# A change to a kernel

A Trainium2 kernel in raw Bass. Each change is traced through the code before it is run; then its result is given, and at the end why.

## The inputs

From the reference program:

~~~python
D_MODEL = 2048
BATCH = 1
SEQ = 256
DEPTH = 1
CHUNK = 64
Q_BLOCK = 128
ROPE_THETA = 500000.0
ROPE_FRACTION = 4
NORM_EPS = 1e-6
ATTN_HEAD_DIM = 128
ATTN_WIDTH = D_MODEL // 2
ATTN_HEADS = ATTN_WIDTH // ATTN_HEAD_DIM
ATTN_KV_HEADS = max(1, ATTN_HEADS // 4)
KV_WIDTH = ATTN_KV_HEADS * ATTN_HEAD_DIM
IDX_HEADS = 8
IDX_HEAD_DIM = 64
TOPK_MAX = 256
RWKV_HEAD_DIM = 64
RWKV_WIDTH = D_MODEL - ATTN_WIDTH
RWKV_HEADS = RWKV_WIDTH // RWKV_HEAD_DIM
DECAY_LORA = 64
ICLR_LORA = 64
GATE_LORA = 64
GN_EPS = 64e-5
MIX_WIDTH = ATTN_WIDTH + RWKV_WIDTH
D_FF = 5632
PROJ_SPLITS = (ATTN_WIDTH, KV_WIDTH, KV_WIDTH,
               IDX_HEADS * IDX_HEAD_DIM, IDX_HEAD_DIM, IDX_HEADS,
               RWKV_WIDTH, RWKV_WIDTH, RWKV_WIDTH,
               DECAY_LORA, ICLR_LORA, GATE_LORA)
PROJ_WIDTH = sum(PROJ_SPLITS)
kernel_name = 'hymba_dsa_rwkv7_macaron_block'
~~~

The reference program's inputs, by name, type and shape:

~~~text
x: float32 [1, 256, 2048]
ffn1_norm: float32 [1, 2048]
ffn1_w_gate: float32 [1, 2048, 5632]
ffn1_w_up: float32 [1, 2048, 5632]
ffn1_w_down: float32 [1, 5632, 2048]
mix_norm: float32 [1, 2048]
w_in: float32 [1, 2048, 5384]
w_out: float32 [1, 2048, 2048]
rwkv_mu_r: float32 [1, 1024]
rwkv_mu_k: float32 [1, 1024]
rwkv_mu_v: float32 [1, 1024]
rwkv_mu_w: float32 [1, 64]
rwkv_mu_a: float32 [1, 64]
rwkv_mu_g: float32 [1, 64]
rwkv_w0: float32 [1, 1024]
rwkv_w2: float32 [1, 64, 1024]
rwkv_a0: float32 [1, 1024]
rwkv_a2: float32 [1, 64, 1024]
rwkv_g2: float32 [1, 64, 1024]
rwkv_k_k: float32 [1, 1024]
rwkv_k_a: float32 [1, 1024]
rwkv_r_k: float32 [1, 16, 64]
rwkv_gn_gain: float32 [1, 1024]
rwkv_gn_bias: float32 [1, 1024]
ffn2_norm: float32 [1, 2048]
ffn2_w_gate: float32 [1, 2048, 5632]
ffn2_w_up: float32 [1, 2048, 5632]
ffn2_w_down: float32 [1, 5632, 2048]
final_norm: float32 [2048]
~~~

## The kernel

This version passes the check below. Parts that the changes do not touch are left out, as marked.

~~~python
from contextlib import ExitStack
import numpy as np
import concourse.bass as bass
from concourse import mybir
F32 = mybir.dt.float32
F32R = mybir.dt.float32r
ALU = mybir.AluOpType
ACT = mybir.ActivationFunctionType
AX = mybir.AxisListType
P = 128
D = 2048
S = 256
TB = S // P
F = 5632
COLS = 512
KD = D // P
KF = F // P
NORM_EPS = 1e-6
AW = 1024
RW = 1024
NT = RW // P
SLOTS = 4
KT = 2
GD = KD // KT
GF = KF // KT
FC = F // COLS
DC = D // COLS
MIX_GROUPS = 11 * GD + DC * GD
AH = 8
KVW = 256
ATT_SCALE = float(P) ** -0.5
IDX_HEADS = 8
IDX_SCALE = (IDX_HEADS ** -0.5) * (64 ** -0.5)
# ... lines 34 to 42 left out
CONST_WIDTH = 2816
# ... lines 44 to 56 left out
        half = rot // 2
# ... lines 58 to 69 left out
def build(nc, a, out):
    with ExitStack() as ctx:
        address = {}
        def sb(name, shape, dt=F32):
            handle = ctx.enter_context(nc.sbuf_tensor(name, shape, dt))
            address[name] = nc.sbuf_base - 4 * int(np.prod(shape[1:]))
            return handle
        def pb(name, shape):
            return ctx.enter_context(nc.psum_tensor(name, shape, F32))
        def sem(name):
            return ctx.enter_context(nc.semaphore(name))
# ... lines 81 to 84 left out
        xh = sb("xh", [P, KD, S], F32R)
        xl = sb("xl", [P, KD, S], F32R)
        consts = sb("consts", [P, CONST_WIDTH])
        ident = consts[:, 0:128]
# ... lines 89 to 95 left out
        prow = sb("prow", [P, P])
        pcol = sb("pcol", [P, P])
# ... lines 98 to 104 stand in the diff
        arena = sb("arena", [P, 11 * UNIT // 4])
# ... lines 106 to 112 stand in the diff
        ar = at("ar", [P, 2, NT, S], arena, 0)
        kk, r = ar[:, 0, :, :], ar[:, 1, :, :]
        k, v = at("k", [P, NT, S], arena, 2), at("v", [P, NT, S], arena, 3)
        temp = at("temp", [P, 5, S], arena, 7)
        qk = at("qk", [P, 10, S], arena, plus=61 * KB)
        vals = at("vals", [P, TB, S], arena, plus=71 * KB)
        qi = at("qi", [P, 5, S], arena, plus=73 * KB)
        lora = at("lora", [P, 2, S], arena, plus=78 * KB)
# ... lines 121 to 126 stand in the diff
        relu = (at("relu0", [P, IDX_HEADS, P], stage, 0), at("relu1", [P, IDX_HEADS, S], raw, 0))
        prob_t = at("prob_t", [P, TB, AH, P], xl, 1)
# ... lines 129 to 136 left out
        bonus = at("bonus", [P, NT, S], arena, 5)
# ... lines 138 to 164 left out
        psA = pb("psA", [P, TB, COLS])
        psB = pb("psB", [P, TB, COLS])
        psT = pb("psT", [P, 2 * COLS])
        psM = pb("psM", [P, 2 * COLS])
        pA, pB = (ps[:, :, :].rearrange("p b c -> p (b c)") for ps in (psA, psB))
        pT, pM = psT[:, :], psM[:, :]
        PER = 2 * GD
        m0 = FC * PER + DC * GF
        raw_landed = [sem(f"raw_landed{i}") for i in range(SLOTS)]
        hi_ready = sem("hi_ready")
        lo_ready = sem("lo_ready")
        group_used = sem("group_used")
        const_landed = sem("const_landed")
        tables_landed = sem("tables_landed")
        params_turned = sem("params_turned")
        params_ready = sem("params_ready")
        x_landed = [sem(f"x_landed{c}") for c in range(DC)]
# ... lines 182 to 188 stand in the diff
        silu_ready = sem("silu_ready")
        act_ready = sem("act_ready")
        act_turned = sem("act_turned")
        hh_ready = sem("hh_ready")
# ... lines 193 to 199 stand in the diff
        lora_landed = sem("lora_landed")
        round_full = sem("round_full")
        round_read = [sem(f"round_read{i}") for i in range(4)]
        sys_stored = sem("sys_stored")
        sys_landed = sem("sys_landed")
        inv_stored = sem("inv_stored")
        inv_landed = sem("inv_landed")
        multiplied = sem("multiplied")
        substituted = sem("substituted")
        def load_group(sp, src, base, n, per, j, ncol=COLS):
            g = base + j
            slot = g % SLOTS
            if not (isinstance(n, int) and g + n * per < SLOTS):
                sp.wait_ge(hi_ready, n * per + g - SLOTS + 1)
                sp.wait_ge(lo_ready, n * per + g - SLOTS + 1)
            sp.dma_start(raw[:, slot, :, 0:ncol], src).then_inc(raw_landed[slot], 16)
        def split_hi(base, n, per, j, ncol=COLS):
            g = base + j
            slot = g % SLOTS
            extra = 16 * min(max(g // SLOTS + 1 - m0 // SLOTS, 0), GD // SLOTS)
            nc.scalar.wait_ge(raw_landed[slot], n * (16 * per // SLOTS) + 16 * (g // SLOTS + 1) + extra)
            if not (isinstance(n, int) and g + n * per < SLOTS):
                nc.scalar.wait_ge(group_used, n * per + g - SLOTS + 1)
            nc.scalar.copy(whi[:, slot, :, 0:ncol], raw[:, slot, :, 0:ncol]).then_inc(hi_ready, 1)
        def split_lo(base, n, per, j, ncol=COLS):
            g = base + j
            slot = g % SLOTS
            nc.vector.wait_ge(hi_ready, n * per + g + 1)
            if not (isinstance(n, int) and g + n * per < SLOTS):
                nc.vector.wait_ge(group_used, n * per + g - SLOTS + 1)
            nc.vector.tensor_tensor(wlo[:, slot, :, 0:ncol], raw[:, slot, :, 0:ncol],
                                    whi[:, slot, :, 0:ncol].bitcast(F32), ALU.subtract).then_inc(lo_ready, 1)
        def wait_group(base, n, per, j):
            nc.tensor.wait_ge(lo_ready, n * per + base + j + 1)
        def project_tokens(ps, h, l, base, n, per, j, k0, first, last, ncol=COLS):
            wait_group(base, n, per, j)
            slot = (base + j) % SLOTS
            for t in range(KT):
                for tb in range(TB):
                    tok = slice(tb * P, tb * P + P)
                    for p, (lhs, rhs) in enumerate(((h, whi), (h, wlo), (l, whi))):
                        mm = nc.tensor.matmul(ps[:, tb, 0:ncol], lhs[:, k0 + t, tok], rhs[:, slot, t, 0:ncol],
                                              start=(first and t == 0 and p == 0),
                                              stop=(last and t == KT - 1 and p == 2))
            mm.then_inc(group_used, 1)
        def rows(w, k0):
            return w[k0 * P:(k0 + KT) * P, :].rearrange("(t p) n -> p t n", p=P)
        def squares_act(f, c):
            if f == 0:
                nc.scalar.wait_ge(x_landed[c], 16)
            else:
                nc.scalar.wait_ge(x_added, DC * (f - 1) + c + 1)
            for tb in range(TB):
                nc.scalar.activation(silu[:, tb, :], x[:, tb, c * COLS:(c + 1) * COLS], ACT.Square,
# ... lines 254 to 322 stand in the diff
            chunk(0)
# ... lines 324 to 339 stand in the diff
                    .then_inc(hh_ready, 1)
            def chunk(n, first):
                for j in range(PER):
                    if not (first and j < SLOTS):
                        split_hi(base, n, PER, j)
# ... lines 345 to 350 stand in the diff
            with nc.scalar.Fori(2, FC) as n:
                chunk(n, False)
            down = base + FC * PER
            for j in range(SLOTS):
                split_hi(down, 0, 2 * GF, j)
            turned_hi(FC - 1)
            for j in range(SLOTS, DC * GF):
# ... lines 358 to 370 stand in the diff
                                        hh[:, bass.ds(n * 4, 4), :].bitcast(F32), ALU.subtract)\
                    .then_inc(hl_ready, 1)
            def chunk(n, first):
                for j in range(PER):
                    if not (first and j < SLOTS):
# ... lines 376 to 383 stand in the diff
                chunk(n, False)
            down = base + FC * PER
# ... lines 386 to 389 left out
            for c in range(DC):
                for j in range(GF):
                    if c or j >= SLOTS:
# ... lines 393 to 405 stand in the diff
                if not (isinstance(n, int) and n == 0 and f == 0):
                    nc.tensor.wait_ge(hl_ready, n + f * FC)
# ... lines 408 to 412 left out
            def chunk(n, first):
                if not first:
# ... lines 415 to 420 stand in the diff
                    turn(n - 1)
# ... lines 422 to 427 stand in the diff
            down = base + FC * PER
            nc.tensor.wait_ge(silu_ready, (f + 1) * FC)
            nc.tensor.wait_ge(hl_ready, (f + 1) * FC - 1)
            for c in range(DC):
# ... lines 432 to 437 stand in the diff
                        nc.tensor.wait_ge(hl_ready, (f + 1) * FC)
                    project_tokens((psA, psB)[c % 2], hh, hl, down, 0, 0, c * GF + j, j * KT,
                                   j == 0, j == GF - 1)
        FFN_GROUPS = FC * PER + DC * GF
        ki_col, wi_col, rkv_col = 2048, 2112, 2120
        lora_col = rkv_col + 3 * RW
        KI, WI, LORA = 0, 64, 72
        SMALL = LORA + 192
        NCH = 11
        in_col = [None] + [rkv_col + i * COLS for i in (2, 3, 0, 1, 4, 5)] + [AW, AW + 2 * KVW, 0, COLS]
        m0 = FFN_GROUPS
        w0_out = m0 + NCH * GD
# ... lines 450 to 491 left out
            return mm
# ... lines 493 to 500 stand in the diff
            for i, (lo, n) in enumerate(((0, P), (P, P), (2 * P, 64))):
# ... lines 502 to 509 left out
        def win_groups(g0, g1):
            for g in range(g0, g1):
                c, j = g // GD, g % GD
                base = m0 + c * GD
                if c >= 2 and j == 0:
                    nc.tensor.wait_ge(in_read, c - 1)
                wait_group(base, 0, 0, j)
                if c == 7:
                    project_small_tokens(pB, 2 * S, S, 2 * P, 2 * P, base, j, j * KT, j == 0, j == GD - 1)
                    mm = project_channels(pB, (0, 1), base, 0, 0, j, j * KT, j == 0, j == GD - 1)
                else:
                    mm = project_channels((pA, pB)[c % 2], range(4), base, 0, 0, j, j * KT,
                                          j == 0, j == GD - 1)
                mm.then_inc(group_used, 1)
# ... lines 524 to 551 stand in the diff
                     ("idx", 2), ("idx", 3), ("akv", 0), ("akv", 1), ("m1", 0), ("m1", 1), ("m2", 0), ("m2", 1),
# ... lines 553 to 561 left out
        before = {name: sum(pair[other] == pair[name] and number[other] < number[name] for other in number)
                  for name in number}
        def fill(name, i):
            if before[name, i]:
                nc.tensor.wait_ge(round_read[pair[name, i]], before[name, i])
            return PAIRS[pair[name, i]]
        def filled(mm):
            mm.then_inc(round_full, 1)
        def full(eng, name, i):
            eng.wait_ge(round_full, number[name, i] + 1)
            return PAIRS[pair[name, i]]
        def read(ins, name, i):
            ins.then_inc(round_read[pair[name, i]], 1)
        def stored(eng, name, i):
            eng.wait_ge(round_read[pair[name, i]], before[name, i] + 1)
# ... lines 577 to 597 left out
        V, A, T = nc.vector, nc.scalar, nc.tensor
        def tt(out, a0, a1, op):
            return V.tensor_tensor(out, a0, a1, op)
        def vdone(ins, name):
            done(ins, name)
            after(name)
        def vread(ins, name, i):
            read(ins, name, i)
            stored(nc.vector, name, i)
        def adone(ins, name):
            done(ins, name)
            nc.scalar.wait_ge(steps[name], 1)
        def aread(ins, name, i):
            read(ins, name, i)
            stored(nc.scalar, name, i)
# ... lines 613 to 648 left out
        def probabilities_dve(tb):
# ... lines 650 to 652 left out
            vdone(tt(att[tb][:, :, 0:nk], att[tb][:, :, 0:nk],
                     top[tb][:, 2 * AH:3 * AH].unsqueeze(2).to_broadcast([P, AH, nk]), ALU.mult), f"prob{tb}")
# ... lines 655 to 662 stand in the diff
                ps = full(A, "idx", 2 * tb + i)
# ... lines 664 to 667 left out
        def exponentials_act(tb):
            nk = (tb + 1) * P
            need(A, f"max{tb}")
            for h in range(AH):
                last = A.activation(att[tb][:, h, 0:nk], att[tb][:, h, 0:nk], ACT.Exp, bias=top[tb][:, h:h + 1],
                                    accum_out=top[tb][:, AH + h:AH + h + 1])
            adone(last, f"exp{tb}")
        def turned_probabilities_act(tb):
            for i in range(1 + tb):
                ps = full(A, "pt", tb + i)
                if tb and i == 0:
                    full(A, "pv", 0)
# ... lines 680 to 686 stand in the diff
            tok = slice(tb * P, tb * P + P)
# ... lines 688 to 729 left out
        def lerp(arr, t0, n, tag, mus, rows_=P):
# ... lines 731 to 734 left out
            for t in range(n):
                last = V.scalar_tensor_tensor(part[:, t, :], diff[:, t, :], mus(t0 + t), part[:, t, :],
                                              ALU.mult, ALU.add)
            vdone(last, tag)
        def win_dve():
# ... lines 740 to 745 stand in the diff
            lerp(lora, 1, 1, "lora_g", lambda t: pcol2[0:64, 1:2], 64)
            splits(17, 21)
            V.wait_ge(in_read, 2)
# ... lines 749 to 757 left out
            V.wait_ge(in_read, 3)
# ... lines 759 to 770 left out
            vread(V.tensor_scalar(hstat[0:RH, 0, :], ps[0:RH, 0:S], 1e-24, None, ALU.max), "kn", 0)
# ... lines 772 to 794 left out
                vread(tt(kk[:, 4 * i:4 * i + 4, :], kk[:, 4 * i:4 * i + 4, :], tiles(ps), ALU.mult), "kb", i)
# ... lines 796 to 815 left out
            V.wait_ge(in_read, 7)
# ... lines 817 to 820 left out
                vread(tt(bonus[:, 4 * i:4 * i + 4, :], v[:, 4 * i:4 * i + 4, :], tiles(ps), ALU.mult), "bonus", i)
            splits(64, 69)
            V.wait_ge(in_read, 8)
            rope_heads(qk[0:32, 8:10, :], temp[0:32, 0:2, :], "k")
            splits(69, 77)
            V.wait_ge(in_read, 9)
# ... lines 827 to 840 stand in the diff
                    last = A.activation(dst[:, 4 * i + t, :], tiles(ps)[:, t, :], ACT.Sigmoid,
# ... lines 842 to 869 left out
            splits(70, 78)
# ... lines 871 to 877 stand in the diff
        def rwkv_systems():
# ... lines 879 to 888 left out
        def rwkv_dve():
# ... lines 890 to 965 left out
            for i in range(2):
# ... lines 967 to 969 left out
                for t in range(4 * i, 4 * i + 4):
                    last = V.tensor_scalar(y[:, t, :], y[:, t, :], col("gn_gain", t), col("gn_bias", t),
# ... lines 972 to 975 left out
                if i == 0:
                    split_lo(w0_out, 0, 0, 3)
# ... lines 978 to 985 stand in the diff
                ps = full(A, "g", i)
# ... lines 987 to 993 left out
        def rwkv_act():
# ... lines 995 to 1027 left out
            adone(A.activation(hstat[0:RH, 1, :], hstat[0:RH, 0, :], ACT.Sqrt), "gn_root")
            for g in range(2, SLOTS):
# ... lines 1030 to 1036 stand in the diff
                for t in range(4):
                    mm = T.matmul(ps[:, t * S:(t + 1) * S], lhs(4 * i + t), rhs, start=True, stop=True)
# ... lines 1039 to 1059 left out
        def turn_tokens(name, tile_of):
            for i in range(TB):
                ps = fill(name, i)
                for t in range(NT):
                    mm = T.transpose(ps[:, t * P:(t + 1) * P], tile_of(t, i), ident)
# ... lines 1065 to 1071 stand in the diff
            need(T, "tanh")
            channel_rounds("z", lambda t: lora_w[0:64, t * P:(t + 1) * P], lora[0:64, 0, :])
# ... lines 1074 to 1226 left out
        def mix_sp_dmas(eng):
# ... lines 1228 to 1239 left out
            eng.wait_ge(inv_stored, 32)
# ... lines 1241 to 1247 left out
        def out_pe():
# ... lines 1249 to 1251 left out
            for c in range(DC):
                if c >= 2:
                    T.wait_ge(x_added, DC + c - 1)
# ... lines 1255 to 1267 stand in the diff
                xc = x[:, :, c * COLS:(c + 1) * COLS]
                tt(xc, (psA, psB)[c % 2][:, :, :], xc, ALU.add).then_inc(x_added, 1)
            for g in range(SLOTS, DC * GD):
# ... lines 1271 to 1277 stand in the diff
            full(sp, "pt", 2)
            out_load(sp, 0, DC * GD)
# ... lines 1280 to 1302 stand in the diff
            out_pe()
        added_before_down = [0, 2 * DC]
        ffn1, ffn2 = a["ffn1"], a["ffn2"]
        base2 = FFN_GROUPS + MIX_GROUPS
        block = ctx.enter_context(nc.Block())
        @block.sync
        def _(sp):
            xv = a["x"].rearrange("(b p) d -> p b d", p=P)
# ... lines 1311 to 1388 stand in the diff
def launch(nc, args, out):
# ... lines 1390 to 1395 left out
    a["consts"] = nc.inline_tensor(constants(), "constants").ap()
# ... lines 1397 to 1412 left out
~~~

## The check

Each version is built for the chip and then run in the instruction-level simulator with its race detector on. The run must end, and the outputs must be finite and agree with the reference within bounds. A version can fail by a data race, a semaphore race, a deadlock, NaN or inf, wrong values, a read of memory that it has not written, or a refusal by the build. The simulator fills memory that was never written with NaN and refuses most reads of bytes that still belong to an earlier tile.

## Change 1, to the kernel above

~~~diff
--- before.py
+++ after.py
@@ -98,7 +98,8 @@
         prow2 = sb("prow2", [2, P])
         pcol2 = sb("pcol2", [P, 2])
         squares = sb("squares", [P, TB, DC])
-        ss = sb("ss", [P, 6])
+        ss = sb("ss", [P, 4, 4])
+        rstd = ss[:, :, 2:4]
         stage = sb("stage", [P, 2, TB, COLS])
         silu, act = stage[:, 0], stage[:, 1]
         UNIT = NT * S * 4
@@ -106,7 +107,6 @@
         def at(name, shape, where, unit=0, plus=0, dt=F32):
             return nc.alloc_sbuf_tensor_at(name, shape, dt, offset=address[where.name] + unit * UNIT + plus)
         KB = 1024
-        xs = at("xs", [P, TB, D], arena)
         fgain = at("fgain", [P, D], xl)
         hh = at("hh", [P, KF, S], arena, dt=F32R)
         hl = at("hl", [P, KF, S], arena, plus=KF * S * 4, dt=F32R)
@@ -121,6 +121,11 @@
         lora_w = at("lora_w", [P, RW], arena, plus=80 * KB)
         lora_g = at("lora_g", [P, RW], arena, plus=84 * KB)
         small_tok = at("small_tok", [P, TB, 320], arena, 5)
+        mix_hi_at = (at("mix_hi0", [P, NT, S], arena, 0, dt=F32R), at("mix_hi1", [P, NT, S], arena, 1, dt=F32R))
+        mix_lo_at = (at("mix_lo0", [P, NT, S], arena, 6, dt=F32R), at("mix_lo1", [P, NT, S], arena, 4, dt=F32R))
+        rows_of = at("rows_of", [P, TB, P], arena, 10)
+        token_scale = sb("token_scale", [P, S])
+        widx_scale = sb("widx_scale", [P, TB])
         widx = sb("widx", [P, TB, IDX_HEADS])
         att = (at("att0", [P, AH, P], raw, 1, 4 * KB), at("att1", [P, AH, S], raw, 0))
         turned = at("turned", [P, AH, S], raw, 0)
@@ -182,7 +187,9 @@
         square_ready = sem("square_ready")
         norm_step = sem("norm_step")
         root_ready = sem("root_ready")
-        xs_ready = [sem(f"xs_ready{tb}") for tb in range(TB)]
+        first_landed = sem("first_landed")
+        gained = sem("gained")
+        rows_ready = sem("rows_ready")
         xs_turned = sem("xs_turned")
         xh_ready = sem("xh_ready")
         xl_ready = sem("xl_ready")
@@ -193,7 +200,8 @@
         hl_ready = sem("hl_ready")
         x_added = sem("x_added")
         gain_landed = sem("gain_landed")
-        out_ready = sem("out_ready")
+        scaled_act = sem("scaled_act")
+        scaled_dve = sem("scaled_dve")
         out_stored = sem("out_stored")
         in_read = sem("in_read")
         a_rest = sem("a_rest")
@@ -254,69 +262,57 @@
                                      accum_out=squares[:, tb, c:c + 1]).then_inc(square_ready, 1)
                 nc.scalar.wait_ge(square_ready, TB * (DC * f + c) + tb + 1)
         HALF = D // 2
-        def norm_act(f):
-            for c in range(DC):
-                if f == 0 or c == DC - 1:
-                    squares_act(f, c)
+        def root_act(f):
             nc.scalar.wait_ge(norm_step, 3 * f + 2)
-            nc.scalar.activation(ss[:, 2:4], ss[:, 0:2], ACT.Sqrt).then_inc(root_ready, 1)
-            if f < 3:
-                nc.scalar.wait_ge(norm_step, 3 * f + 3)
-                for h in range(2):
-                    nc.scalar.activation(xs[:, 0, h * HALF:(h + 1) * HALF], x[:, 0, h * HALF:(h + 1) * HALF],
-                                         ACT.Copy, scale=ss[:, 4:5]).then_inc(xs_ready[0], 1)
-        def norm_dve(f):
+            nc.scalar.activation(ss[:, f, 0:2], ss[:, f, 0:2], ACT.Sqrt).then_inc(root_ready, 1)
+        def mean_dve(f):
             nc.vector.wait_ge(square_ready, TB * DC * (f + 1))
-            nc.vector.tensor_reduce(ss[:, 0:2], squares[:, :, :], AX.X, ALU.add).then_inc(norm_step, 1)
+            nc.vector.tensor_reduce(ss[:, f, 0:2], squares[:, :, :], AX.X, ALU.add).then_inc(norm_step, 1)
             nc.vector.wait_ge(norm_step, 3 * f + 1)
-            nc.vector.tensor_scalar(ss[:, 0:2], ss[:, 0:2], 1.0 / D, NORM_EPS, ALU.mult, ALU.add)\
+            nc.vector.tensor_scalar(ss[:, f, 0:2], ss[:, f, 0:2], 1.0 / D, NORM_EPS, ALU.mult, ALU.add)\
                 .then_inc(norm_step, 1)
+        def inverse_dve(f):
             nc.vector.wait_ge(root_ready, f + 1)
-            nc.vector.reciprocal(ss[:, 4:6], ss[:, 2:4]).then_inc(norm_step, 1)
-            nc.vector.wait_ge(norm_step, 3 * f + 3)
-            if f < 3:
-                for h in range(2):
-                    nc.vector.tensor_scalar(xs[:, 1, h * HALF:(h + 1) * HALF], x[:, 1, h * HALF:(h + 1) * HALF],
-                                            ss[:, 5:6], None, ALU.mult).then_inc(xs_ready[1], 1)
+            nc.vector.reciprocal(rstd[:, f, :], ss[:, f, 0:2]).then_inc(norm_step, 1)
+        def rstd_ready(eng, f):
+            eng.wait_ge(norm_step, 3 * f + 3)
         QK = 4
-        def turn_norm(f):
-            for q in range(KD // QK):
+        def turn_x(f, c):
+            if f == 0:
+                nc.tensor.wait_ge(x_landed[c], 16)
+            else:
+                nc.tensor.wait_ge(x_added, DC * (f - 1) + c + 1)
+            if c >= 2 or f:
+                nc.tensor.wait_ge(xl_ready, DC * f + c - 1)
+            ps = (psT, psM)[c % 2]
+            for t in range(QK):
                 for tb in range(TB):
-                    nc.tensor.wait_ge(xs_ready[tb], 2 * f + q // 2 + 1)
-                if q >= 2 or f:
-                    nc.tensor.wait_ge(xl_ready, (KD // QK) * f + max(q - 1, 0))
-                ps = (psT, psM)[q % 2]
-                for t in range(QK):
-                    for tb in range(TB):
-                        k = q * QK + t
-                        mm = nc.tensor.transpose(ps[:, t * S + tb * P:t * S + tb * P + P],
-                                                 xs[:, tb, k * P:k * P + P], ident)
-                mm.then_inc(xs_turned, 1)
-        def norm_hi(f):
-            for q in range(KD // QK):
-                nc.scalar.wait_ge(xs_turned, (KD // QK) * f + q + 1)
-                if q == 0:
-                    nc.scalar.wait_ge(params_ready, 1)
-                ps = (psT, psM)[q % 2]
-                for t in range(QK):
-                    k = q * QK + t
-                    g = f * KD + k
-                    mm = nc.scalar.activation(xh[:, k, :], ps[:, t * S:t * S + S], ACT.Copy, scale=pcol[:, g:g + 1])
-                mm.then_inc(xh_ready, 1)
-        def norm_lo(f):
-            for q in range(KD // QK):
-                nc.vector.wait_ge(xh_ready, (KD // QK) * f + q + 1)
-                ps = (psT, psM)[q % 2]
-                for t in range(QK):
-                    k = q * QK + t
-                    g = f * KD + k
-                    mm = nc.vector.scalar_tensor_tensor(xl[:, k, :], ps[:, t * S:t * S + S], pcol[:, g:g + 1],
-                                                        xh[:, k, :].bitcast(F32), ALU.mult, ALU.subtract)
-                mm.then_inc(xl_ready, 1)
+                    k = c * QK + t
+                    mm = nc.tensor.transpose(ps[:, t * S + tb * P:t * S + tb * P + P], x[:, tb, k * P:k * P + P], ident)
+            mm.then_inc(xs_turned, 1)
+        def x_hi(f, c):
+            nc.scalar.wait_ge(xs_turned, DC * f + c + 1)
+            if c == 0:
+                nc.scalar.wait_ge(params_ready, 1 + (f > 0))
+            ps = (psT, psM)[c % 2]
+            for t in range(QK):
+                k = c * QK + t
+                g = f * KD + k
+                mm = nc.scalar.activation(xh[:, k, :], ps[:, t * S:t * S + S], ACT.Copy, scale=pcol[:, g:g + 1])
+            mm.then_inc(xh_ready, 1)
+        def x_lo(f, c):
+            nc.vector.wait_ge(xh_ready, DC * f + c + 1)
+            ps = (psT, psM)[c % 2]
+            for t in range(QK):
+                k = c * QK + t
+                g = f * KD + k
+                mm = nc.vector.scalar_tensor_tensor(xl[:, k, :], ps[:, t * S:t * S + S], pcol[:, g:g + 1],
+                                                    xh[:, k, :].bitcast(F32), ALU.mult, ALU.subtract)
+            mm.then_inc(xl_ready, 1)
         def ffn_load(sp, f, base, w_gate, w_up, w_down):
             def chunk(n):
                 col = n * COLS
-                for j in range(GD):
+                for j in range(SLOTS if f == 0 and isinstance(n, int) else 0, GD):
                     load_group(sp, rows(w_gate, j * KT)[:, :, bass.ds(col, COLS)], base, n, PER, j)
                 for j in range(GD):
                     load_group(sp, rows(w_up, j * KT)[:, :, bass.ds(col, COLS)], base, n, PER, GD + j)
@@ -324,16 +320,24 @@
             with sp.Fori(1, FC) as n:
                 chunk(n)
             down = base + FC * PER
+            if f == 1:
+                sp.wait_ge(group_used, down)
+                sp.dma_start(fgain[:, :], a["final_norm"].rearrange("(o d) -> o d", o=1).to_broadcast([P, D]))\
+                    .then_inc(gain_landed, 16)
             with sp.Fori(0, DC // 2) as m:
                 for j in range(2 * GF):
                     col = (2 * m + j // GF) * COLS
                     load_group(sp, rows(w_down, (j % GF) * KT)[:, :, bass.ds(col, COLS)], down, m, 2 * GF, j)
-        def ffn_act(f, base):
+        def ffn_act(f, base, first_act):
             def silu_gate(n):
                 nc.scalar.wait_ge(group_used, n * PER + (base + GD))
                 if not (isinstance(n, int) and n == 0 and f == 0):
                     nc.scalar.wait_ge(act_ready, n + f * FC)
-                nc.scalar.activation(silu[:, :, :], psA[:, :, :], ACT.Silu).then_inc(silu_ready, 1)
+                if isinstance(n, int) and n == 0:
+                    rstd_ready(nc.scalar, 2 * f)
+                for tb in range(TB):
+                    last = nc.scalar.activation(silu[:, tb, :], psA[:, tb, :], ACT.Silu, scale=rstd[:, 2 * f, tb:tb + 1])
+                last.then_inc(silu_ready, 1)
             def turned_hi(n):
                 nc.scalar.wait_ge(act_turned, n + (f * FC + 1))
                 nc.scalar.copy(hh[:, bass.ds(n * 4, 4), :], psT[:, :].rearrange("p (t s) -> p t s", t=4))\
@@ -345,6 +349,8 @@
                     if j == GD + SLOTS - 1:
                         if not first:
                             turned_hi(n - 1)
+                        else:
+                            first_act()
                         silu_gate(n)
             chunk(0, True)
             chunk(1, False)
@@ -358,13 +364,18 @@
                 split_hi(down, 0, 0, j)
                 if j > GF and j % GF == 2 * SLOTS - 1:
                     squares_act(2 * f + 1, j // GF - 1)
-        def ffn_dve(f, base):
+                if f == 0 and j > GF and j % GF == 3 * SLOTS - 1:
+                    x_hi(1, j // GF - 1)
+        def ffn_dve(f, base, first_dve):
             def gate_up(n):
                 nc.vector.wait_ge(silu_ready, n + (f * FC + 1))
                 nc.vector.wait_ge(group_used, n * PER + (base + PER))
                 if not (isinstance(n, int) and n == 0 and f == 0):
                     nc.vector.wait_ge(act_turned, n + f * FC)
-                nc.vector.tensor_tensor(act[:, :, :], psB[:, :, :], silu[:, :, :], ALU.mult).then_inc(act_ready, 1)
+                for tb in range(TB):
+                    last = nc.vector.scalar_tensor_tensor(act[:, tb, :], psB[:, tb, :], rstd[:, 2 * f, tb:tb + 1],
+                                                          silu[:, tb, :], ALU.mult, ALU.mult)
+                last.then_inc(act_ready, 1)
             def turned_lo(n):
                 nc.vector.wait_ge(hh_ready, n + (f * FC + 1))
                 nc.vector.tensor_tensor(hl[:, bass.ds(n * 4, 4), :], psT[:, :].rearrange("p (t s) -> p t s", t=4),
@@ -376,8 +387,11 @@
                         split_lo(base, n, PER, j)
                     if j == SLOTS - 1 and not first:
                         gate_up(n - 1)
-                    if j == GD + SLOTS - 1 and not first:
-                        turned_lo(n - 1)
+                    if j == GD + SLOTS - 1:
+                        if first:
+                            first_dve()
+                        else:
+                            turned_lo(n - 1)
             chunk(0, True)
             chunk(1, False)
             with nc.vector.Fori(2, FC) as n:
@@ -393,13 +407,31 @@
                         split_lo(down, 0, 0, c * GF + j)
                     if c and j == SLOTS - 1:
                         add_down(f, down, c - 1)
-            add_down(f, down, DC - 1)
+                    if f == 0 and c and j == 3 * SLOTS - 1:
+                        x_lo(1, c - 1)
+                    if f == 1 and c and j == 3 * SLOTS - 1:
+                        gain_dve(c - 1)
         def add_down(f, down, c):
             nc.vector.wait_ge(group_used, down + (c + 1) * GF)
             ps = (psA, psB)[c % 2]
             nc.vector.scalar_tensor_tensor(x[:, :, c * COLS:(c + 1) * COLS], ps[:, :, :], 0.5,
                                            x[:, :, c * COLS:(c + 1) * COLS], ALU.mult, ALU.add)\
                 .then_inc(x_added, 1)
+        def gain_dve(c):
+            if c == 0:
+                nc.vector.wait_ge(gain_landed, 16)
+            nc.vector.wait_ge(square_ready, TB * (3 * DC + c + 1))
+            cols_ = slice(c * COLS, (c + 1) * COLS)
+            tt(x[:, :, cols_], x[:, :, cols_], fgain[:, cols_].unsqueeze(1).to_broadcast([P, TB, COLS]), ALU.mult)\
+                .then_inc(gained, 1)
+        def turn_params():
+            nc.tensor.wait_ge(const_landed, 16 * (6 + len(_CHANNELS)))
+            nc.tensor.transpose(psM[:, 0:P], prow[:, :], ident)
+            nc.tensor.transpose(psM[:, P:P + 2], prow2[:, :], ident[0:2, 0:2]).then_inc(params_turned, 1)
+        def params_dve():
+            nc.vector.wait_ge(params_turned, 2)
+            nc.vector.tensor_copy(pcol2[:, :], psM[:, P:P + 2])
+            nc.vector.tensor_copy(pcol[:, KD:P], psM[:, KD:P]).then_inc(params_ready, 1)
         def ffn_pe(f, base):
             def turn(n):
                 nc.tensor.wait_ge(act_ready, n + (f * FC + 1))
@@ -415,6 +447,11 @@
                     nc.tensor.wait_ge(silu_ready, n + f * FC)
                 for j in range(GD):
                     if first and j % 2 == 0:
+                        if f == 0:
+                            for q in ((0, 1), (2,), (3,), ())[j // 2]:
+                                turn_x(0, q)
+                        elif j == 4:
+                            turn_x(2, 3)
                         nc.tensor.wait_ge(xl_ready, 4 * (2 * f) + j // 2 + 1)
                     project_tokens(psA, xh, xl, base, n, PER, j, j * KT, j == 0, j == GD - 1)
                 if not first:
@@ -422,6 +459,8 @@
                 for j in range(GD):
                     project_tokens(psB, xh, xl, base, n, PER, GD + j, j * KT, j == 0, j == GD - 1)
             chunk(0, True)
+            if f == 0:
+                turn_params()
             chunk(1, False)
             with nc.tensor.Fori(2, FC) as n:
                 chunk(n, False)
@@ -432,6 +471,8 @@
                 if c >= 2:
                     nc.tensor.wait_ge(x_added, added_before_down[f] + c - 1)
                 for j in range(GF):
+                    if f == 0 and c and j == 2 * SLOTS:
+                        turn_x(1, c - 1)
                     if c == 0 and j == SLOTS:
                         turn(FC - 1)
                     if c == 0 and j == (KF - 4) // KT:
@@ -493,8 +534,16 @@
         def win_small():
             for j in range(GD):
                 if j % 2 == 0:
+                    if j == 4:
+                        turn_x(1, 3)
                     nc.tensor.wait_ge(xl_ready, 4 + j // 2 + 1)
                 project_tokens(psA, xh, xl, m0, 0, 0, j, j * KT, j == 0, j == GD - 1, SMALL)
+        def spread_scale():
+            T.wait_ge(rows_ready, 2)
+            ps = fill("scale", 0)
+            for tb in range(TB):
+                mm = T.matmul(ps[:, tb * P:(tb + 1) * P], rows_of[:, tb, :], ident, start=True, stop=True)
+            filled(mm)
         def turn_small():
             T.wait_ge(in_read, 1)
             ps = fill("small", 0)
@@ -524,28 +573,43 @@
         def tiles(ps):
             return ps[:, :].rearrange("p (t s) -> p t s", s=S)
         def in_out(c):
-            nc.scalar.wait_ge(group_used, m0 + (c + 1) * GD)
             ps = (pA, pB)[c % 2]
             if c == 0:
-                nc.scalar.copy(small_tok[:, :, 0:64], psA[:, :, KI:KI + 64])
-                nc.scalar.copy(small_tok[:, :, 64:128], psA[:, :, KI:KI + 64])
-                nc.scalar.copy(small_tok[:, :, 128:320], psA[:, :, LORA:LORA + 192])
-                last = nc.scalar.activation(widx[:, :, :], psA[:, :, WI:WI + IDX_HEADS], ACT.Copy, scale=IDX_SCALE)
-            elif c < 7:
+                nc.scalar.wait_ge(group_used, m0 + GD)
+                rstd_ready(nc.scalar, 1)
+                nc.scalar.wait_ge(rows_ready, 1)
+                for tb in range(TB):
+                    row = rstd[:, 1, tb:tb + 1]
+                    nc.scalar.activation(small_tok[:, tb, 0:64], psA[:, tb, KI:KI + 64], ACT.Copy, scale=row)
+                    nc.scalar.activation(small_tok[:, tb, 64:128], psA[:, tb, KI:KI + 64], ACT.Copy, scale=row)
+                    nc.scalar.activation(small_tok[:, tb, 128:320], psA[:, tb, LORA:LORA + 192], ACT.Copy, scale=row)
+                    last = nc.scalar.activation(widx[:, tb, :], psA[:, tb, WI:WI + IDX_HEADS], ACT.Copy,
+                                                scale=widx_scale[:, tb:tb + 1])
+                last.then_inc(in_read, 1)
+                return
+            nc.vector.wait_ge(group_used, m0 + (c + 1) * GD)
+            def scaled(out, tiles_):
+                n = out.shape[1]
+                return tt(out, tiles_, token_scale[:, :].unsqueeze(1).to_broadcast([P, n, S]), ALU.mult)
+            if c == 1:
+                stored(nc.vector, "scale", 0)
+            if c < 7:
                 half = 4 * ((c - 1) % 2)
                 if c == 5:
-                    full(nc.scalar, "bonus", 1)
-                last = nc.scalar.copy((k, r, v)[(c - 1) // 2][:, half:half + 4, :], tiles(ps))
+                    full(nc.vector, "bonus", 1)
+                last = scaled((k, r, v)[(c - 1) // 2][:, half:half + 4, :], tiles(ps))
             elif c == 7:
-                nc.scalar.copy(qk[:, 8:10, :], tiles(pB)[:, 0:2, :])
-                last = nc.scalar.copy(vals[:, :, :], tiles(pB)[:, 2:4, :])
+                scaled(qk[:, 8:10, :], tiles(pB)[:, 0:2, :])
+                for tb in range(TB):
+                    last = nc.vector.tensor_scalar(vals[:, tb, :], tiles(pB)[:, 2 + tb, :], rstd[:, 1, tb:tb + 1], None,
+                                                   ALU.mult)
             elif c == 8:
-                last = nc.scalar.copy(qi[:, 0:4, :], tiles(ps))
+                last = scaled(qi[:, 0:4, :], tiles(ps))
             else:
-                last = nc.scalar.copy(qk[:, 4 * (c - 9):4 * (c - 8), :], tiles(ps))
+                last = scaled(qk[:, 4 * (c - 9):4 * (c - 8), :], tiles(ps))
             last.then_inc(in_read, 1)
         PAIRS = (pA, pB, pT, pM)
-        early = [("small", 0), ("z", 0), ("z", 1), ("za", 0), ("za", 1), ("kn", 0), ("kb", 0), ("kb", 1), ("bonus", 0), ("bonus", 1),
+        early = [("scale", 0), ("small", 0), ("z", 0), ("z", 1), ("za", 0), ("za", 1), ("kn", 0), ("kb", 0), ("kb", 1), ("bonus", 0), ("bonus", 1),
                  ("vt", 0), ("vt", 1), ("at", 0), ("at", 1)]
         by_turns = [("bx", i) for i in range(4)] + [("kx", i) for i in range(4)]
         by_turns += [("idx", 0), ("idx", 1), ("g", 0), ("g", 1), ("bt", 0), ("bt", 1), ("kt", 0), ("kt", 1),
@@ -655,8 +719,8 @@
         def attended_lo(tb):
             need(V, f"att_hi{tb}")
             ps = PAIRS[pair["pv", tb]]
-            vread(tt(xl[:, 0:AH, tb * P:tb * P + P], ps[:, :].rearrange("p (h q) -> p h q", q=P),
-                     xh[:, 0:AH, tb * P:tb * P + P].bitcast(F32), ALU.subtract), "pv", tb)
+            vread(tt(mix_lo_at[0][:, :, tb * P:tb * P + P], ps[:, :].rearrange("p (h q) -> p h q", q=P),
+                     mix_hi_at[0][:, :, tb * P:tb * P + P].bitcast(F32), ALU.subtract), "pv", tb)
         def index_act(tb):
             nk = (tb + 1) * P
             for i in range(2):
@@ -680,7 +744,7 @@
                 aread(A.copy(prob_t[:, i, :, :], ps[:, :].rearrange("p (h q) -> p h q", q=P)), "pt", tb + i)
         def attended_hi(tb):
             ps = full(A, "pv", tb)
-            adone(A.copy(xh[:, 0:AH, tb * P:tb * P + P], ps[:, :].rearrange("p (h q) -> p h q", q=P)),
+            adone(A.copy(mix_hi_at[0][:, :, tb * P:tb * P + P], ps[:, :].rearrange("p (h q) -> p h q", q=P)),
                   f"att_hi{tb}")
         def index_pe(tb):
             nk = (tb + 1) * P
@@ -740,6 +804,8 @@
             def splits(g0, g1):
                 for g in range(g0, g1):
                     split_lo(m0, 0, 0, g, SMALL if g < GD else COLS)
+                    if g > 2 * GD and g % GD == SLOTS - 1:
+                        in_out(g // GD - 1)
             splits(SLOTS, 17)
             stored(V, "small", 0)
             lerp(lora, 0, 1, "lora_wa", lambda t: pcol2[:, 0:1])
@@ -827,14 +893,19 @@
             rope(qi[:, :, :], temp[:, 0:5, :], cos_i, sin_i, P, 5, [8 + i for i in range(8)] + list(range(8))
                  + list(range(16, 32)), "qi")
             splits(77, NCH * GD)
+            in_out(NCH - 1)
         def rope_heads(arr, swap_buf, tag):
             rope(arr, swap_buf, cos_q, sin_q, 32, arr.shape[1], [16 + i for i in range(16)] + list(range(16)), tag)
         def win_act():
             def splits(g0, g1):
                 for g in range(g0, g1):
                     split_hi(m0, 0, 0, g, SMALL if g < GD else COLS)
-                    if g > GD and g % GD == SLOTS - 1:
-                        in_out(g // GD - 1)
+                    if g == GD + SLOTS - 1:
+                        A_scale()
+                        in_out(0)
+            def A_scale():
+                ps = full(A, "scale", 0)
+                aread(A.copy(token_scale[:, :], ps[:, 0:S]), "scale", 0)
             def sigmoids(name, dst, bias, i):
                 ps = full(A, name, i)
                 for t in range(4):
@@ -871,7 +942,6 @@
             for i in range(2):
                 copy_tokens("at", a_tok, i)
             splits(78, NCH * GD)
-            in_out(NCH - 1)
         def copy_tokens(name, dst, i):
             ps = full(A, name, i)
             aread(A.copy(dst[:, i, :], ps[:, :]), name, i)
@@ -978,8 +1048,8 @@
             for i in range(2):
                 half = slice(4 * i, 4 * i + 4)
                 need(V, f"mix_hi{i}")
-                vdone(tt(xl[:, NT + 4 * i:NT + 4 * i + 4, :], y[:, half, :],
-                         xh[:, NT + 4 * i:NT + 4 * i + 4, :].bitcast(F32), ALU.subtract), f"mix_lo{i}")
+                vdone(tt(mix_lo_at[1][:, half, :], y[:, half, :], mix_hi_at[1][:, half, :].bitcast(F32),
+                         ALU.subtract), f"mix_lo{i}")
         def systems_act():
             index_act(0)
             for i in range(2):
@@ -1030,7 +1100,7 @@
                 split_hi(w0_out, 0, 0, g)
             for i in range(2):
                 need(A, f"y_gated{i}")
-                adone(A.copy(xh[:, NT + 4 * i:NT + 4 * i + 4, :], y[:, 4 * i:4 * i + 4, :]), f"mix_hi{i}")
+                adone(A.copy(mix_hi_at[1][:, 4 * i:4 * i + 4, :], y[:, 4 * i:4 * i + 4, :]), f"mix_hi{i}")
         def channel_rounds(name, lhs, rhs, width=S):
             for i in range(2):
                 ps = fill(name, i)
@@ -1065,7 +1135,9 @@
                 filled(mm)
         def win_pe():
             win_small()
-            win_groups(GD, 12)
+            win_groups(GD, GD + 2)
+            spread_scale()
+            win_groups(GD + 2, 12)
             turn_small()
             win_groups(12, 19)
             T.wait_ge(lora_landed, 48)
@@ -1255,13 +1327,17 @@
                 for j in range(GD):
                     if c == 0 and j in (4, 6):
                         need(T, f"mix_lo{(j - 4) // 2}")
-                    project_tokens((psA, psB)[c % 2], xh, xl, w0_out, 0, 0, c * GD + j, j * KT,
-                                   j == 0, j == GD - 1)
+                    if c and j == GD - 2:
+                        turn_x(2, c - 1)
+                    part = j // (GD // 2)
+                    project_tokens((psA, psB)[c % 2], mix_hi_at[part], mix_lo_at[part], w0_out, 0, 0, c * GD + j,
+                                   j % (GD // 2) * KT, j == 0, j == GD - 1)
         def out_act():
             for g in range(SLOTS, DC * GD):
                 split_hi(w0_out, 0, 0, g)
                 if g > GD and g % GD == 2 * SLOTS - 1:
                     squares_act(2, g // GD - 1)
+                    x_hi(2, g // GD - 1)
         def out_dve():
             def add(c):
                 V.wait_ge(group_used, w0_out + (c + 1) * GD)
@@ -1271,7 +1347,14 @@
                 split_lo(w0_out, 0, 0, g)
                 if g > GD and g % GD == SLOTS - 1:
                     add(g // GD - 1)
+                if g > GD and g % GD == 2 * SLOTS - 1:
+                    x_lo(2, g // GD - 1)
+            split_lo(base2, 0, PER, 0)
+            split_lo(base2, 0, PER, 1)
+            split_lo(base2, 0, PER, 2)
             add(DC - 1)
+            split_lo(base2, 0, PER, 3)
+            x_lo(2, 3)
         def mix_load_all(sp):
             mix_load(sp)
             mix_sp_dmas(sp)
@@ -1280,23 +1363,29 @@
         def mix_act():
             for j in range(SLOTS):
                 split_hi(m0, 0, 0, j, SMALL)
-            norm_act(1)
-            norm_hi(1)
+            x_hi(1, 3)
+            squares_act(1, 3)
+            root_act(1)
             win_act()
             systems_act()
             rwkv_act()
             out_act()
         def mix_dve():
-            for j in range(SLOTS):
+            for j in range(SLOTS - 1):
                 split_lo(m0, 0, 0, j, SMALL)
-            norm_dve(1)
-            norm_lo(1)
+            add_down(0, FC * PER, DC - 1)
+            split_lo(m0, 0, 0, SLOTS - 1, SMALL)
+            x_lo(1, 3)
+            mean_dve(1)
+            inverse_dve(1)
+            rstd_ready(V, 1)
+            V.tensor_scalar(widx_scale[:, :], rstd[:, 1, :], IDX_SCALE, None, ALU.mult).then_inc(rows_ready, 1)
+            V.tensor_copy(rows_of[:, :, :], rstd[:, 1, :].unsqueeze(2).to_broadcast([P, TB, P])).then_inc(rows_ready, 1)
             win_dve()
             rwkv_systems()
             rwkv_dve()
             out_dve()
         def mix_pe():
-            turn_norm(1)
             win_pe()
             systems_pe()
             rwkv_pe()
@@ -1311,78 +1400,102 @@
             for c in range(DC):
                 sp.dma_start(x[:, :, c * COLS:(c + 1) * COLS], xv[:, :, c * COLS:(c + 1) * COLS])\
                     .then_inc(x_landed[c], 16)
+                load_group(sp, rows(ffn1[0], c * KT)[:, :, 0:COLS], 0, 0, PER, c)
             ffn_load(sp, 0, 0, *ffn1)
             mix_load_all(sp)
             ffn_load(sp, 1, base2, *ffn2)
-            sp.wait_ge(group_used, base2 + FC * PER)
-            sp.dma_start(fgain[:, :], a["final_norm"].rearrange("(o d) -> o d", o=1).to_broadcast([P, D]))\
-                .then_inc(gain_landed, 16)
             ov = out.rearrange("(b p) d -> p b d", p=P)
-            for n in range(2 * TB):
-                tb, cols_ = n // 2, slice((n % 2) * HALF, (n % 2 + 1) * HALF)
-                sp.wait_ge(out_ready, n + 1)
-                sp.dma_start(ov[:, tb, cols_], xs[:, tb, cols_]).then_inc(out_stored, 16)
-            sp.wait_ge(out_stored, 16 * 2 * TB)
+            for c in (0, 1, 2, 3):
+                sp.wait_ge((scaled_dve, scaled_act)[c % 2], c // 2 + 1)
+                sp.dma_start(ov[:, :, c * COLS:(c + 1) * COLS], x[:, :, c * COLS:(c + 1) * COLS]).then_inc(out_stored, 16)
+            sp.wait_ge(out_stored, 16 * DC)
+        @block.gpsimd
+        def _(pool):
+            n = KD
+            for name in ("mix_norm", "ffn2_norm"):
+                pool.dma_start(prow[n:n + KD, :], a[name].rearrange("(k p) -> k p", p=P)).then_inc(const_landed, 16)
+                n += KD
+            for name in _CHANNELS:
+                pool.dma_start(prow[n:n + NT, :], a[name].rearrange("(k p) -> k p", p=P)).then_inc(const_landed, 16)
+                n += NT
+            for row, col_, name in ((0, 0, "rwkv_mu_w"), (0, 64, "rwkv_mu_a"), (1, 0, "rwkv_mu_g"), (1, 64, "rwkv_mu_g")):
+                pool.dma_start(prow2[row:row + 1, col_:col_ + 64], a[name].rearrange("(o n) -> o n", o=1))\
+                    .then_inc(const_landed, 16)
         @block.scalar
         def _(act):
-            act.dma_start(consts[:, 0:P], a["consts"][:, 0:P]).then_inc(const_landed, 16)
-            n = 0
-            for name in ("ffn1_norm", "mix_norm", "ffn2_norm"):
-                act.dma_start(prow[n:n + KD, :], a[name].rearrange("(k p) -> k p", p=P)).then_inc(const_landed, 16)
-                n += KD
-            for name in _CHANNELS:
-                act.dma_start(prow[n:n + NT, :], a[name].rearrange("(k p) -> k p", p=P)).then_inc(const_landed, 16)
-                n += NT
-            for row, col_, name in ((0, 0, "rwkv_mu_w"), (0, 64, "rwkv_mu_a"), (1, 0, "rwkv_mu_g"), (1, 64, "rwkv_mu_g")):
-                act.dma_start(prow2[row:row + 1, col_:col_ + 64], a[name].rearrange("(o n) -> o n", o=1))\
-                    .then_inc(const_landed, 16)
-            norm_act(0)
-            for j in range(2):
-                split_hi(0, 0, PER, j)
-            norm_hi(0)
-            for j in range(2, SLOTS):
-                split_hi(0, 0, PER, j)
-            ffn_act(0, 0)
+            act.dma_start(consts[:, 0:P], a["consts"][:, 0:P]).then_inc(first_landed, 16)
+            act.dma_start(prow[0:KD, :], a["ffn1_norm"].rearrange("(k p) -> k p", p=P)).then_inc(first_landed, 16)
+            def squares_first():
+                for c in range(DC):
+                    squares_act(0, c)
+                root_act(0)
+            x_hi(0, 0)
+            split_hi(0, 0, PER, 0)
+            x_hi(0, 1)
+            split_hi(0, 0, PER, 1)
+            x_hi(0, 2)
+            split_hi(0, 0, PER, 2)
+            x_hi(0, 3)
+            split_hi(0, 0, PER, 3)
+            ffn_act(0, 0, squares_first)
             mix_act()
             for j in range(SLOTS):
                 split_hi(base2, 0, PER, j)
-            norm_act(2)
-            norm_hi(2)
-            ffn_act(1, base2)
-            norm_act(3)
+            x_hi(2, 3)
+            def squares_last():
+                squares_act(2, 3)
+                root_act(2)
+            ffn_act(1, base2, squares_last)
+            squares_act(3, 3)
+            root_act(3)
+            rstd_ready(act, 3)
+            for c in (1, 3):
+                act.wait_ge(gained, c + 1)
+                for tb in range(TB):
+                    xc = x[:, tb, c * COLS:(c + 1) * COLS]
+                    last = nc.scalar.activation(xc, xc, ACT.Copy, scale=rstd[:, 3, tb:tb + 1])
+                last.then_inc(scaled_act, 1)
         @block.vector
         def _(dve):
             dve.wait_ge(params_turned, 1)
-            nc.vector.tensor_copy(pcol2[:, :], psM[:, P:P + 2])
-            nc.vector.tensor_copy(pcol[:, :], psM[:, 0:P]).then_inc(params_ready, 1)
-            norm_dve(0)
-            for j in range(2):
-                split_lo(0, 0, PER, j)
-            norm_lo(0)
-            for j in range(2, SLOTS):
-                split_lo(0, 0, PER, j)
-            ffn_dve(0, 0)
+            nc.vector.tensor_copy(pcol[:, 0:KD], psM[:, 0:KD]).then_inc(params_ready, 1)
+            x_lo(0, 0)
+            split_lo(0, 0, PER, 0)
+            x_lo(0, 1)
+            split_lo(0, 0, PER, 1)
+            x_lo(0, 2)
+            split_lo(0, 0, PER, 2)
+            x_lo(0, 3)
+            split_lo(0, 0, PER, 3)
+            def mean_first():
+                mean_dve(0)
+                inverse_dve(0)
+                rstd_ready(dve, 0)
+                params_dve()
+            ffn_dve(0, 0, mean_first)
             mix_dve()
-            for j in range(SLOTS):
-                split_lo(base2, 0, PER, j)
-            norm_dve(2)
-            norm_lo(2)
-            ffn_dve(1, base2)
-            norm_dve(3)
-            dve.wait_ge(gain_landed, 16)
-            for n in range(2 * TB):
-                tb, cols_ = n // 2, slice((n % 2) * HALF, (n % 2 + 1) * HALF)
-                nc.vector.scalar_tensor_tensor(xs[:, tb, cols_], x[:, tb, cols_], ss[:, 4 + tb:5 + tb],
-                                               fgain[:, cols_], ALU.mult, ALU.mult).then_inc(out_ready, 1)
+            def mean_second():
+                mean_dve(2)
+                inverse_dve(2)
+                rstd_ready(dve, 2)
+            ffn_dve(1, base2, mean_second)
+            add_down(1, base2 + FC * PER, DC - 1)
+            mean_dve(3)
+            gain_dve(DC - 1)
+            inverse_dve(3)
+            rstd_ready(dve, 3)
+            dve.wait_ge(gained, DC)
+            for c in (0, 2):
+                for tb in range(TB):
+                    xc = x[:, tb, c * COLS:(c + 1) * COLS]
+                    last = nc.vector.tensor_scalar(xc, xc, rstd[:, 3, tb:tb + 1], None, ALU.mult)
+                last.then_inc(scaled_dve, 1)
         @block.tensor
         def _(pe):
-            pe.wait_ge(const_landed, 16 * (8 + len(_CHANNELS)))
-            nc.tensor.transpose(psM[:, 0:P], prow[:, :], ident)
-            nc.tensor.transpose(psM[:, P:P + 2], prow2[:, :], ident[0:2, 0:2]).then_inc(params_turned, 1)
-            turn_norm(0)
+            pe.wait_ge(first_landed, 32)
+            nc.tensor.transpose(psM[:, 0:KD], prow[0:KD, :], ident[0:KD, 0:KD]).then_inc(params_turned, 1)
             ffn_pe(0, 0)
             mix_pe()
-            turn_norm(2)
             ffn_pe(1, base2)
 _CHANNELS = ["rwkv_mu_r", "rwkv_mu_k", "rwkv_mu_v", "rwkv_w0", "rwkv_a0", "rwkv_k_k", "rwkv_k_a", "rwkv_r_k",
              "rwkv_gn_gain", "rwkv_gn_bias"]
~~~

### Trace

1. The hunks, in order.
   - `ss` becomes [P,4,4] with `rstd = ss[:,:,2:4]`. `xs` goes. `mix_hi_at`/`mix_lo_at` go to arena units 0, 1, 6, 4; `rows_of` to unit 10. `token_scale` and `widx_scale` are new.
   - Semaphores `first_landed`, `gained`, `rows_ready`, `scaled_act` and `scaled_dve` are added; `xs_ready` and `out_ready` go.
   - The norm becomes `turn_x`/`x_hi`/`x_lo` per 512-column chunk on raw x; rstd is applied after the matmuls.
   - `ffn_load` skips four groups for f=0, n=0 and loads `fgain` inside f=1.
   - `ffn_act`, `ffn_dve` and `ffn_pe` gain hooks. `in_out` for c>=1 moves to Vector. A "scale" round is added.
   - The mixer result moves from xh/xl to the arena. The final scale is done in place in x, and most parameters load on gpsimd.

2. First loads. SP alternates an x chunk c with `load_group(..., 0, 0, PER, c)` for c=0..3. `ffn_load` then starts chunk 0 at `range(SLOTS if f == 0 and isinstance(n, int) else 0, GD)`, j=4..7. The line before `with sp.Fori(1, FC)` holds chunk 0's call, `chunk(0)` with an int. Group numbers 0..3 are each loaded once, into slots 0..3, so `raw_landed` counts match.

3. Start of PE. `first_landed` reaches 32 only when both ACT DMAs have fully landed: one wait for the total of all increments. PE transposes `prow[0:KD]` into psM[:, 0:16] and increments `params_turned` to 1. Vector copies pcol[:, 0:16], giving `params_ready` 1. `turn_x(0, 1)` writes psM with no `xl_ready` wait, since c=1, f=0. Does it overwrite psM[:, 0:16] before Vector's copy?
   `ffn_pe` chunk 0, j=0 runs `turn_x(0,0)` then `turn_x(0,1)` back to back. `turn_x(0,1)` waits `x_landed[1]` only; `if c >= 2 or f` is false. The order it needs is Vector's read at `params_ready`, which PE does not wait on in the printed lines. In the old code `turn_norm(0)` had q=1 waiting on `xs_ready[tb]`, whose Vector increments followed the pcol copy in Vector's queue; that wait closed it. Here `x_landed[1]` is a DMA semaphore, unrelated to Vector. `turn_x(0,0)` writes psT and does not wait on Vector either.

4. Are there left-out lines that could add such a wait? Printed around it are `ffn_pe`'s `def chunk(n, first)` with `if not first: ...`, so the wait there is for later chunks. Within j=0 the hunk shows `for q in ((0, 1), (2,), (3,), ())[j // 2]: turn_x(0, q)` before `xl_ready`. Nothing in `turn_x` or `@block.tensor` waits `params_ready`. In `@block.tensor` the sequence `wait first_landed`, transpose, `ffn_pe(0, 0)` is complete. PE's write of psM bank 0 (t=0, columns 0..255) and Vector's read of psM[:, 0:16] are thus unordered. The PSUM page of the Trainium skill says a TensorE write and a VectorE read in the same bank and quadrant at once raise a collision. The race detector sees a write after read that no edge orders.

5. Could ACT provide the edge? `x_hi(0,0)` waits `params_ready` 1, but PE reaches `xl_ready` >= 1 only after `turn_x(0,1)` has issued. `x_landed[1]` comes from SP, which waits on nothing from Vector before chunk 1: `load_group` with n=0, g<4 has no wait. So no transitive path exists. The finding stands.

6. `turn_params` later. PE after chunk 0 waits `const_landed` 16*(6+10)=256; gpsimd issues 2+10+4=16 DMAs, 256. It writes psM after chunk 0's matmuls, which waited `xl_ready` 4 at j=6, so x_lo's psM reads are over. `params_dve` reads at `params_turned` 2. The first Vector hook sits at j=11 of split_lo; that split needs `group_used` 8, met by PE without Vector's later work. But `first_dve` then stalls Vector until `turn_params`, which PE reaches after all 16 groups of chunk 0. Can PE finish group 15 when Vector is held after split_lo j=11?
   Vector's order is split_lo(4)..split_lo(11), then at j == GD + SLOTS - 1 = 11 `first_dve()`, including `params_dve` with `wait_ge(params_turned, 2)`. PE's groups 12..15 need `lo_ready` 13..16, which Vector issues only after `params_dve`. PE calls `turn_params()` after `chunk(0, True)` returns, that is after group 15. PE therefore waits for `lo_ready` 13 and Vector for `params_turned` 2: a cycle.

7. The cycle is checked against the printed loops. The diff shows `if j == GD + SLOTS - 1: if first: first_dve()` inside `for j in range(PER)`, PER=16, GD=8. `mean_first` calls `mean_dve(0)`, `inverse_dve(0)`, `rstd_ready(dve, 0)`, then `params_dve()`. In PE, `chunk(0, True)` is followed by `if f == 0: turn_params()`, and the body loops psB over j=0..7, waiting groups 8..15. `wait_group` needs `lo_ready >= 0 + 0 + j + 1`, 13 for group 12. The splits 0..3 were done up front and 4..11 before the hook, so `lo_ready` stands at 12.
   `params_turned` is incremented only by the first transpose and by `turn_params`. Is the `split_lo` for j=11 before the hook and 12 after? The loop order gives yes. Nothing else calls `split_lo` for group 12.

8. Other places, briefly. `fgain` sits over xl; its load waits `group_used` `down`, after the f=1 gate/up matmuls, so xl is free. `gain_dve(c)` waits `square_ready` 8*... = 2*(12+c+1), met by `squares_act(3,c)`. The "scale" fill precedes "small" in `early`, matching PE's order. `mix_hi_at[0]` at unit 0 aliases kk; its last reader lies in left-out lines. These do not alter the two findings.

9. Ranking. The psM overlap of step 3 has no edge on any schedule, and both accesses fall in the first microseconds: Vector's copy follows PE's first transpose while `turn_x(0,1)` needs x chunk 1 landed, so the detector can report it even when timing would be kind. The deadlock of step 6 is certain on every schedule but comes only after twelve groups. A race detector that compares accesses by ordering would meet the early pair first; one that demanded overlap in time might let it by, as x chunk 1 lands well after the parameters, and the run would then stop at the cycle. The hang is independent of timing, and it is the stronger fault: Vector cannot pass `params_turned` 2 and PE cannot pass `lo_ready` 13. The forecast is a hang, with the early data race next.

Verdict before the run: it deadlocks (chance of passing: 3 in 100).

### Result

The version failed with a data race.

~~~text
PsumBankConflict: PSUM bank conflict (core 0): PE WRITE(psM) and the earlier DVE READ(psM) both use PSUM bank 6, partitions 0-31, and nothing orders them: the earlier instruction is DVE instruction #1 and engine PE is only synchronized with DVE instructions through #0.
Prior Instruction I-3369 : DVE TensorCopy wait:S[params_turned]>=1 out=[dt.float32@pcol_set:[[128, 128], [1, 16]]] in=[dt.float32@psM_set:[[1024, 128], [1, 16]]]  update:S[params_ready]++1
Current Instruction I-5443 :  PE Matmult wait:S[x_landed1]>=16 out=[dt.float32@psM_set:[[1024, 128], [1, 128]]] in=[dt.float32@consts_set:[[2816, 128], [1, 128]], dt.float32@x_set+512:[[4096, 128], [1, 128]]] start_tensor_calc=True stop_tensor_calc=True is_transpose=True tile_size=(128, 128) tile_position=(0, 0) 
~~~

## Trying a fix

Step 3 holds: PE I-5443, waiting only on `x_landed1`, overwrites `psM` after DVE I-3369 read it; a `params_ready` wait is missing. Step 6's cycle is mended too, with a twin: group 3 needs `lo_ready` 4, issued after `x_lo(0, 3)`, whose transpose follows group 3.

~~~diff
--- before.py
+++ after.py
@@ -281,4 +281,6 @@
             if f == 0:
                 nc.tensor.wait_ge(x_landed[c], 16)
+                if c == 1:
+                    nc.tensor.wait_ge(params_ready, 1)
             else:
                 nc.tensor.wait_ge(x_added, DC * (f - 1) + c + 1)
@@ -449,5 +451,5 @@
                     if first and j % 2 == 0:
                         if f == 0:
-                            for q in ((0, 1), (2,), (3,), ())[j // 2]:
+                            for q in ((0, 1), (2, 3), (), ())[j // 2]:
                                 turn_x(0, q)
                         elif j == 4:
@@ -457,9 +459,9 @@
                 if not first:
                     turn(n - 1)
+                elif f == 0:
+                    turn_params()
                 for j in range(GD):
                     project_tokens(psB, xh, xl, base, n, PER, GD + j, j * KT, j == 0, j == GD - 1)
             chunk(0, True)
-            if f == 0:
-                turn_params()
             chunk(1, False)
             with nc.tensor.Fori(2, FC) as n:
~~~

The new wait orders the copy before `turn_x(0, 1)`. `turn_x(0, 3)` now precedes group 2 and needs only `xl_ready` 2. `turn_params` runs after group 7, past `xl_ready` 4, and Vector reaches `params_dve` once `group_used` is 8, so both cycles open. The risk lies later: `rows_of` shares arena bytes with `lora_w`, and Vector's `in_out(5)` waits for "bonus" 1; both rest on left-out lines. A pass is slightly more likely than not. Chance of passing: 57 in 100.

The patched version failed with a data race.

~~~text
RaceCondition: Single-core race (core 0)
WRITE(rows_of_67) without proper synchronization with prior op WRITE(lora_w_60) that updates lora_landed to 16, but this WRITE only waited on lora_landed >= 0. The prior op is SDMA packets on HWDGE queue of SP (qSPDynamicHW) engines 0,1,2,3,4,5,6,7,8,9,10,11,12,13,14,15 (#285 on engine 0).
Prior Instruction I-716 :  SP DMACopy wait:S[x_added]>=4 out=[dt.float32@lora_w_60_set:[[1024, 64], [1, 1024]]] in=[dt.float32@in_rwkv_w2_set:[[1024, 64], [1, 1024]]] queue=qSPDynamicHW mode=Copy oob_is_err=True cce_op=AluOpType.bypass single_packet=False ant_dge_precooked=False  update:S[lora_landed]+=16
Current Instruction I-3935 : DVE TensorCopy out=[dt.float32@rows_of_67_set:[[256, 128], [1, 256]]] in=[dt.float32@ss_set+6:[[16, 128], [1, 2], [0, 128]]]  update:S[rows_ready]++1
~~~

### A second try, on top of the first

The run shows that the first `psM` race is gone and that another fault, which it hid, now shows. The first try's forecast had named it as a risk. `rows_of` starts at arena unit 10, 10 × 8 KB = 80 KB, exactly where `lora_w` starts (`plus=80 * KB`). SP's I-716 loads `lora_w` once `x_added` is 4; DVE I-3935 writes `rows_of` later, having waited for no `lora_landed`. Waiting would cure only the report: the rows would then overwrite weights needed by the "z" round. `rows_of` needs bytes free until `spread_scale` has read them. Unit 0 held `xs` over this same stretch before the change, and `hh` there is finished, since `add_down` waits for its last group. Vector's `kk` work likely starts only after `splits(SLOTS, 17)`, whose `group_used` wait follows `spread_scale`.

~~~diff
--- before.py
+++ after.py
@@ -124,5 +124,5 @@
         mix_hi_at = (at("mix_hi0", [P, NT, S], arena, 0, dt=F32R), at("mix_hi1", [P, NT, S], arena, 1, dt=F32R))
         mix_lo_at = (at("mix_lo0", [P, NT, S], arena, 6, dt=F32R), at("mix_lo1", [P, NT, S], arena, 4, dt=F32R))
-        rows_of = at("rows_of", [P, TB, P], arena, 10)
+        rows_of = at("rows_of", [P, TB, P], arena, 0)
         token_scale = sb("token_scale", [P, S])
         widx_scale = sb("widx_scale", [P, TB])
~~~

`rows_of` takes 1 KB of unit 0, clear of the `lora`, `lora_w` and `lora_g` bytes, and adds no space. Its write follows the last reads of `hh`, and its reader is done before the likely first write of `kk`. A load or copy into unit 0 in a left-out line could still collide, and `in_out(5)` waiting for "bonus" 1 on Vector could still stop the run. The mixer's later rounds are untested, so the odds stay moderate. Chance of passing: 62 in 100.

The patched version passed the check.

The pass confirms the three orderings and the move of `rows_of` together; no hunk was tested alone, and the patched version was not run on a chip. It cures the faults and keeps the change. "Over this same stretch" is false: `xs` was read out before the mixer's first group, `rows_of` after its tenth. "Needs only `xl_ready` 2" omits `x_landed[3]`. “Writes `rows_of` later” is not assured: nothing orders I-716 and I-3935, so either may land last. The `kk` argument guessed at left-out lines.

## Why change 1 failed

The deciding rule, from the message and the PSUM page of the Trainium skill, is that two engines' accesses to one bank and quadrant need semaphore order. In the earlier kernel `turn_norm(0)` waited on `xs_ready[tb]`, and Vector issued the increments of `xs_ready[1]` after the pcol copy.

On a chip, overlap in time raises a collision and can corrupt the read, and an earlier PE write would spoil the gains. The two may miss each other when x chunk 1 lands late; not run.

The second fault has its own rule: names placed by offset may share bytes, and each pair that does needs an order in which no owner's data is lost before it is read. `hl` also covers unit 10, from 44 KB to 88 KB, but the load of `lora_w` (I-716) waits for `x_added` 4, and the last `add_down` of the first FFN waits for the matmuls that read `hl`. `xs` ended at 16 KB. `rows_of` was new there and had no such order.

The trace in hindsight. Steps 3 to 5 found the reported pair. Step 9 ranked it wrongly: "one that demanded overlap in time might let it by". The message's "nothing orders them" shows a detector that judges by order, and `turn_x(0, 1)` stands at j=0, before any cycle can stop PE.

Step 7's "`lo_ready` stands at 12" is also false, as is "The splits 0..3 were done up front": the cycle at group 3, which no step visited, would have stopped it at 3. Step 9's "comes only after twelve groups" falls with it, and so does step 6's claim that `group_used` 8 is "met by PE without Vector's later work": PE stops at group 3. The cycle of step 6 would be met once that one is gone. Neither was run alone; the patched version has neither, since `turn_x(0, 3)` comes before group 2 and `turn_params()` ahead of the psB loop.

Step 1 noted `rows_of` at unit 10, but no step compared that with `lora_w` at `plus=80 * KB`. The first try named the overlap as a risk and left it in place, and its run stopped there.

To carry over. When a removed wait also ordered a PSUM bank's reuse behind another engine's read, look for its replacement at the first reuse. An unordered pair issued before a deadlock's blocking wait is reported first by a detector that judges by order. Compare the byte range of each new placement by offset with every name already there, loads included.
